# A change to a kernel

A Trainium2 kernel in raw Bass. Each change is traced through the code before it is run; then its result is given, and at the end why.

## The inputs

From the reference program:

~~~python
D_MODEL = 1024
BATCH = 1
SEQ = 256
DEPTH = 2
N_A_LAYERS = DEPTH // 2
N_B_LAYERS = DEPTH - N_A_LAYERS
RMS_EPS = 1e-6
RET_HEADS = D_MODEL // 256
RET_QK_DIM = D_MODEL // RET_HEADS
RET_V_DIM = 2 * D_MODEL // RET_HEADS
RET_IN_WIDTH = 6 * D_MODEL
RET_CHUNK = 128
RET_ROT_BASE = 10000.0
GN_EPS = 1e-6
ATT_HEADS = 16
ATT_HEAD_DIM = D_MODEL // ATT_HEADS
DIL_GROUPS = ((128, 1), (512, 4), (2048, 16))
N_GROUPS = 3
ATT_BLOCK = 128
ROPE_THETA = 500000.0
ROPE_DIMS = ATT_HEAD_DIM // 4
Q_WIDTH = N_GROUPS * ATT_HEADS * ATT_HEAD_DIM
D_FF = 2816
CONV_WIDTH = 3
CTX_LEN = 256
GRID_W = 64
FN_GROUPS = 4
FN_GROUP_DIM = 128
FN_WIDTH = FN_GROUPS * FN_GROUP_DIM
DA_HEADS = 4
DA_HEAD_DIM = 64
DA_V_DIM = 2 * DA_HEAD_DIM
DA_QK_WIDTH = DA_HEADS * 2 * DA_HEAD_DIM
DA_V_WIDTH = DA_HEADS * DA_V_DIM
DA_Q_BLOCK = 128
NA_HEADS = 8
NA_HEAD_DIM = 64
NA_WIDTH = NA_HEADS * NA_HEAD_DIM
NA_ROWS = 8
NA_COLS = 16
NA_Q_BLOCK_W = 16
NA_K_BLOCK_W = 32
ROPE_THETA_2 = 10000.0
def setup_inputs(seed=0):
    out = dict(first_inputs(seed))
    for name, value in second_inputs(seed + 1).items():
        if name != "x":
            out[name + "_2"] = value
    return out
def setup_inputs(seed=0):
    import zlib
    import numpy as np
    out = dict(_drawn_inputs(seed))
    spreads = {}
    factors = {'ret_gn_gain': 2.711,
     'kv_norm': 3.669,
     'norm_ffn_post': 3.246,
     'ffn_conv_b': 3.187,
     'b_ada_2': 3.881,
     'g_mix_2': 8.0,
     'g_ffn_2': 8.0,
     'b_gate_2': 8.0,
     'lam_2': 8.0,
     'subln_g_2': 23.468,
     'rpb_2': 8.0,
     'conv_b_2': 8.0,
     'g_final_2': 8.172}
    for name, (base, spread) in spreads.items():
        noise = np.random.default_rng([zlib.crc32(name.encode()), seed]).standard_normal(out[name].shape)
        drawn = base * np.exp(spread * noise) if base else spread * noise
        out[name] = __import__('jax').numpy.asarray(drawn.astype(out[name].dtype))
    for name, factor in factors.items():
        out[name] = (out[name] * factor).astype(out[name].dtype)
    return out
~~~

## The kernel

This version passes the check below. Parts that the changes do not touch are left out, as marked.

~~~python
import math
from contextlib import ExitStack
import numpy as np
import concourse.bass as bass
from concourse import mybir
F32 = mybir.dt.float32
F32R = mybir.dt.float32r
ALU = mybir.AluOpType
ACT = mybir.ActivationFunctionType
AX = mybir.AxisListType
P = 128
TOK = 256
NT = TOK // P
D = 1024
KD = D // P
BANK = 512
N_BANKS = 8
UNIT = 2048
D_FF = 2816
FF_TILES = D_FF // P
FF_PAIRS = FF_TILES // 2
# ... lines 22 to 27 left out
NA_HEADS = 8
GRID_W, NA_ROWS, NA_COLS = 64, 8, 16
ROWS = TOK // GRID_W
RPB_H, RPB_R = (2 * NA_ROWS - 1) * (2 * NA_COLS - 1), 2 * NA_COLS - 1
# ... lines 32 to 39 left out
def unit_base():
    base, at = {}, 0
    for name, n in unit_counts():
        base[name] = at
        at += n
    return base, at
def column_map():
    at, where = 0, {}
# ... lines 48 to 91 left out
        out.append(np.concatenate([fn(ang), fn(ang)], axis=2).transpose(1, 0, 2).reshape(P, -1))
# ... lines 93 to 107 left out
        halves = []
# ... lines 109 to 111 left out
        out.append(np.concatenate(halves, axis=2).transpose(1, 0, 2).reshape(P, -1))
# ... lines 113 to 118 left out
    def __init__(self, name, sem, step=1):
        self.name, self.sem, self.step, self.count = name, sem, step, {}
        self.counted = False
    def begin(self, do):
        self.do, self.n, self.reached = do, 0, {}
        self.units = self.rounded = self.fills = 0
        self.tail = None
    def mark(self, *events):
        self.n += self.step
        if not self.counted:
            for event in events:
                self.count[event] = self.n
        return self.sem, self.step
    def here(self, event):
        if not self.counted:
            self.count[event] = self.n
    def at(self, event):
        return self.sem, (self.count[event] if self.counted else self.count.get(event, 0))
    def last(self):
        return self.sem, self.n
    def wait_ge(self, sem, value):
        if self.reached.get(id(sem), 0) < value:
            self.reached[id(sem)] = value
            self.do.wait_ge(sem, value)
    def wait_for_all(self, K, event):
        self.wait_ge(*K.pe.at(event))
        self.wait_ge(*K.act.at(event))
        self.wait_ge(*K.dve.at(event))
        self.wait_ge(*K.pool.at(event))
# ... lines 148 to 153 left out
class Split:
    def __init__(self, hi, lo):
        self.hi, self.lo = hi, lo
    def __getitem__(self, key):
        return Split(self.hi[key], self.lo[key])
    def tile(self, k, t):
        return self[:, k, t * P:(t + 1) * P]
class Joined:
    def __init__(self, first, n, rest):
        self.first, self.n, self.rest = first, n, rest
    def tile(self, k, t):
        return self.first.tile(k, t) if k < self.n else self.rest.tile(k - self.n, t)
class Kernel:
# ... lines 167 to 169 left out
    def __init__(self, nc, ctx, dram):
        self.nc, self.dram = nc, dram
        def sb(name, width, dt=F32):
            return ctx.enter_context(nc.sbuf_tensor(name, [P, width], dt))
        def sem(name):
            return ctx.enter_context(nc.semaphore(name))
        def two_views(name, width, here=(F32R, "r"), over=(F32, "f")):
            at = -(-nc.sbuf_base // 32) * 32
            first = sb(f"{name}_{here[1]}", width, here[0])
            return first, nc.alloc_sbuf_tensor_at(f"{name}_{over[1]}", [P, width], over[0], offset=at)
        self.ring_hi = sb("ring_hi", self.SLOTS * UNIT, F32R)
        self.ring_lo, self.ring_raw = two_views("ring_lo", self.SLOTS * UNIT)
# ... lines 182 to 193 stand in the diff
        where, n_cols = column_map()
        self.col_at = where
        self.cols = sb("columns", n_cols)
        self.sums = sb("square_sums", NT * DA_HEADS)[:, :]
        self.keep_cols = sb("lambda_cols", 16)
        self.cond = sb("cond", 16)[:, :]
# ... lines 200 to 202 left out
        self.psum = ctx.enter_context(nc.psum_tensor("acc", [P, N_BANKS, BANK], F32))
        self.pe, self.act, self.dve, self.pool = [Front(n, sem(f"{n}_done")) for n in ("pe", "act", "dve", "pool")]
        self.sp = Front("sp", sem("sp_done"))
        self.w_hi, self.w_lo = sem("weight_hi_rounded"), sem("weight_lo_rounded")
        self.unit_in = [sem(f"unit_in_{i}") for i in range(self.SLOTS)]
        self.dma = {n: Front(n, sem(f"in_{n}"), 16) for n in ("x0", "x1", "hc", "cols", "tab", "tab2", "row", "rpb", "bias0",
# ... lines 209 to 214 stand in the diff
        return self.arena_r[:, offset:offset + width]
    def at(self, offset, width):
        return self.arena[:, offset:offset + width]
    def split_at(self, hi_off, lo_off, n_k):
        v = [self.at_r(o, n_k * TOK).rearrange("p (k t) -> p k t", t=TOK) for o in (hi_off, lo_off)]
        return Split(*v)
# ... lines 221 to 223 left out
    def small(self, key, n=1):
        if key not in self.smalls:
# ... lines 226 to 236 left out
    def raw(self, i):
        base, _ = unit_base()
# ... lines 239 to 243 left out
    def ps(self, key):
        b, n = self.place[key]
        if n == 1:
            return self.psum[:, b, :]
        return self.psum[:, b:b + 2, :].rearrange("p b n -> p (b n)")
def pe_bank(K, pe, key, n=1, bank=None):
    free = K.free_banks
# ... lines 251 to 258 left out
    K.place[key] = (bank, n)
    for b in range(bank, bank + n):
        before = ("free", K.tenant.get(b))
        if before in K.act.count:
            pe.wait_ge(*K.act.at(before))
        if before in K.dve.count:
            pe.wait_ge(*K.dve.at(before))
        K.tenant[b] = key
    return K.ps(key)
def give_bank(K, key):
    b, n = K.place[key]
    K.free_banks += [x for x in range(b, b + n) if x not in K.kept]
# ... lines 271 to 274 left out
    K.kept = banks
def sp_weights(K, sp):
    for i, unit in enumerate(K.order):
# ... lines 278 to 297 left out
def act_unit(K, act, n=1, ahead=None):
    for _ in range(n):
        act.units += 1
        while act.rounded < min(act.units + (K.AHEAD if ahead is None else ahead), len(K.order)):
            act_round(K, act)
def dve_unit(K, dve, n=1, ahead=None):
    for _ in range(n):
        dve.units += 1
        while dve.rounded < min(dve.units + (K.AHEAD if ahead is None else ahead), len(K.order)):
            dve_round(K, dve)
def pe_unit(K, pe, unit):
    i = pe.units
    pe.units += 1
    if not pe.counted:
        K.order.append(unit)
        K.roundings.append(K.roundings[i] + (not K.raw(i)))
    if K.raw(i):
        pe.wait_ge(*K.landed(i))
        return i, K.ring_raw[:, K.slot(i)]
    pe.wait_ge(K.w_lo, K.rounding(i))
    return i, K.unit_tile(i)
def pe_products(pe, out, a, b, start, stop, events=()):
    pe.do.matmul(out, a.hi, b.hi, start=start, stop=False)
    pe.do.matmul(out, a.hi, b.lo, start=False, stop=False)
    end = pe.do.matmul(out, a.lo, b.hi, start=False, stop=stop)
    if events:
        end.then_inc(*pe.mark(*events))
def pe_project(K, pe, s, x, n_k, chunks, ready, behind=None, early=False, between=None, banks=(None, None)):
    for c, units in enumerate(chunks):
        keys = [(s, c, t) for t in range(NT)]
        out = [pe_bank(K, pe, key, 1, bank) for key, bank in zip(keys, banks)]
        for u, unit in enumerate(units):
            i, w = pe_unit(K, pe, unit)
            k_here = min(4, n_k - 4 * u)
            for k in range(k_here):
                kk = 4 * u + k
                pe.wait_ge(*ready(kk))
                for t in range(NT):
# ... lines 336 to 340 left out
                    pe_products(pe, out[t], x.tile(kk, t), w[:, k * BANK:(k + 1) * BANK], kk == 0, kk == n_k - 1, events)
# ... lines 342 to 347 left out
        for key in keys:
            give_bank(K, key)
def pe_wide(K, pe, s, x, n_k, base, ready, behind=None, first=None, between=None):
# ... lines 351 to 353 left out
    for span in spans:
        held = [pe_unit(K, pe, base + u) for u in span]
# ... lines 356 to 358 left out
        for at, (n, k, t) in enumerate(steps):
            i, w = held[n]
            kk = 2 * span[n] + k
            if between and len(span) > 1 and 2 * at == len(steps):
                between()
            pe.wait_ge(*ready(kk))
            for c in range(2):
                events = []
# ... lines 367 to 373 stand in the diff
            first()
        if span[0] == 1:
            if behind:
                behind()
            pe.here((s, "low"))
def pe_turn(K, pe, s, n_k, tile, ready, by_class=False):
    for n, k0 in enumerate(range(0, n_k, 2)):
        key = (s, "T", n)
        ps = pe_bank(K, pe, key)
# ... lines 383 to 397 left out
def act_turn(K, act, s, n_k, out, free=(), scale=None, shift=None, first=0):
    for x in free:
        act.wait_ge(*x)
    for n, k0 in list(enumerate(range(0, n_k, 2)))[first:]:
        key, hi = (s, "T", n), pair(out.hi, k0)
# ... lines 403 to 409 stand in the diff
                if n >= 2:
                    act.wait_ge(*K.dve.at((s, "lo", n - 2)))
                act.do.activation(full[:, HALVES[0]], ps[:, HALVES[0]], ACT.Identity, bias=shift(k0),
                                  scale=scale(k0)).then_inc(*act.mark())
                act.do.activation(full[:, HALVES[1]], ps[:, HALVES[1]], ACT.Identity, bias=shift(k0 + 1),
                                  scale=scale(k0 + 1)).then_inc(*act.mark((s, "full", n), ("free", key)))
                act.wait_ge(*act.last())
            act.do.activation(hi, full, ACT.Copy).then_inc(*act.mark((s, "hi", n)))
        elif scale is not None:
            act.do.activation(hi[:, HALVES[0]], ps[:, HALVES[0]], ACT.Copy, scale=scale(k0)).then_inc(*act.mark())
            act.do.activation(hi[:, HALVES[1]], ps[:, HALVES[1]], ACT.Copy,
                              scale=scale(k0 + 1)).then_inc(*act.mark((s, "hi", n)))
        else:
            act.do.activation(hi, ps, ACT.Copy).then_inc(*act.mark((s, "hi", n)))
def dve_turn(K, dve, s, n_k, out, free=(), scale=None, shift=None, first=0):
    for x in free:
        dve.wait_ge(*x)
    for n, k0 in list(enumerate(range(0, n_k, 2)))[first:]:
# ... lines 428 to 434 stand in the diff
                    dve.wait_ge(*K.act.at((s, "hi", n - 2)))
                    dve.wait_ge(*dve.at((s, "lo", n - 2)))
                dve.do.tensor_scalar(full[:, HALVES[0]], ps[:, HALVES[0]], scale(k0), shift(k0), ALU.mult,
                                     ALU.add).then_inc(*dve.mark())
                dve.do.tensor_scalar(full[:, HALVES[1]], ps[:, HALVES[1]], scale(k0 + 1), shift(k0 + 1), ALU.mult,
                                     ALU.add).then_inc(*dve.mark((s, "full", n), ("free", key)))
                dve.wait_ge(*dve.last())
            dve.wait_ge(*K.act.at((s, "hi", n)))
            dve.do.tensor_tensor(lo, full, hi.bitcast(F32), ALU.subtract).then_inc(*dve.mark((s, "lo", n)))
# ... lines 444 to 451 left out
            dve.do.tensor_tensor(lo, ps, hi.bitcast(F32), ALU.subtract).then_inc(*dve.mark((s, "lo", n), ("free", key)))
EPSILONS = (D * EPS, EPS, P * SUBLN_EPS)
def dve_root(K, dve, key, n=1):
# ... lines 455 to 458 left out
def act_root(K, act, key, total, eps, ready):
    n = total.shape[1]
    act.wait_ge(*K.pool.at("epsilons"))
    act.wait_ge(*ready)
    act.do.activation(K.small((key, "root"), n), total, ACT.Sqrt,
                      bias=K.eps[:, EPSILONS.index(eps):EPSILONS.index(eps) + 1]).then_inc(*act.mark((key, "root")))
def act_warm(K, act, function):
# ... lines 466 to 475 stand in the diff
    dve.do.tensor_tensor_reduce(out=xn[:, 0, :], in0=src[:, 0, :], in1=src[:, 0, :], scale=1.0, scalar=0.0, op0=ALU.mult,
                                op1=ALU.add, accum_out=K.small((s, "total", 0))).then_inc(*dve.mark((s, "square", 0)))
    for t in range(NT):
        r = dve_root(K, dve, (s, t))
        dve.wait_ge(*dve.last())
        for x in ready[t]:
# ... lines 482 to 488 stand in the diff
                      accum_out=K.small((s, "total", 1))).then_inc(*act.mark((s, "square", 1)))
    for t in range(NT):
# ... lines 491 to 497 stand in the diff
def everyone(K, event):
    return [K.pe.at(event), K.act.at(event), K.dve.at(event), K.pool.at(event)]
def pool_row(K, pool, s, src):
    pool.wait_for_all(K, (s, "start"))
    pool.do.dma_start(K.row, src.unsqueeze(0).to_broadcast([P, D])).then_inc(*K.dma["row"].mark((s, "row")))
ADA_GROUPS = 3
def act_cond(K, act):
    act.wait_ge(*K.dma["cols"].at("cols"))
    act.do.activation(K.cond, K.col("cond", 0, 16), ACT.Silu).then_inc(*act.mark("cond"))
def pe_fill(K, pe, count=1):
    base, _ = unit_base()
    for _ in range(count):
        group, k = divmod(pe.fills, KD)
        key = ("ada", group)
        ps = K.ps(key) if k else pe_bank(K, pe, key)
# ... lines 513 to 522 left out
def act_fill(K, act, count=1, ahead=None):
    act_unit(K, act, count, ahead)
    act.fills += count
def dve_fill(K, dve, count=1, ahead=None):
    for _ in range(count):
# ... lines 528 to 540 left out
def pe_tail(K, pe):
    group, pe.tail = pe.tail, None
    if group is None:
        return
    key = ("ada_T", group)
    ps = pe_bank(K, pe, key)
    pe.wait_ge(*K.dve.at(("rows", group)))
    both = K.ident.rearrange("p (c r) -> p c r", r=32)[:, :, 0:2]
    for j in range(4):
        ins = pe.do.matmul(ps[:, 8 * j:8 * j + 8], K.cond_rows[:, j * P:(j + 1) * P], both, start=True, stop=True)
    ins.then_inc(*pe.mark(("full", key)))
    give_bank(K, key)
# ... lines 553 to 557 left out
    key = ("ada_T", group)
    d = K.mod[:, l, 16 * g:16 * g + 16, :]
    dve.wait_ge(*K.pe.at(("full", key)))
    bias = K.col("b_ada", 48 * l + 16 * g, 16).rearrange("p (c j) -> p j c", j=4).unsqueeze(3).to_broadcast([P, 4, 4, 2])
# ... lines 562 to 564 left out
        part, name = (1, "g_mix") if g == 0 else (4, "g_ffn")
# ... lines 566 to 584 left out
        key = (s, "w", t, c)
# ... lines 586 to 597 left out
        key, y = (s, "w", t, c), scratch[:, D + c * BANK:D + (c + 1) * BANK]
# ... lines 599 to 614 left out
def dve_own_norm(K, dve, s, n, src, t, free, gain=None):
    xn, right = normed(K), slice(BANK, D)
# ... lines 617 to 620 left out
    dve.do.tensor_tensor_reduce(out=xn[:, t, right], in0=src[:, t, right], in1=src[:, t, right], scale=1 / D, scalar=EPS,
                                op0=ALU.mult, op1=ALU.add, accum_out=K.small((n, "rest", t))).then_inc(*dve.mark(((n, t), "rest")))
# ... lines 623 to 625 left out
        cols = slice(c * BANK, (c + 1) * BANK)
        if gain is None:
            dve.do.tensor_scalar(xn[:, t, cols], src[:, t, cols], r, None, ALU.mult).then_inc(*dve.mark((n, "xn", t), (n, "xn", t, c)))
# ... lines 629 to 632 left out
    xn = normed(K)
    keys = [(n, "T", i) for i in range(KD // 2)]
# ... lines 635 to 642 left out
    for key in keys:
# ... lines 644 to 648 left out
def pe_close_own(K, pe, s, n, x, n_k, base, ready, behind=None):
    pe_wide(K, pe, s, x, n_k, base, ready, behind)
    for t in range(NT):
        for key in wide_keys(s, t):
# ... lines 653 to 659 left out
        for key in wide_keys(s, t):
# ... lines 661 to 664 left out
def act_wide_units(K, act, s, n_k, behind=None, first=None, ahead=None):
# ... lines 666 to 673 left out
def dve_wide_units(K, dve, s, n_k, behind=None, first=None, ahead=None):
# ... lines 675 to 683 left out
def act_follow_own(K, act, s, n, src, scale, shift=None, columns=()):
# ... lines 685 to 687 left out
def dve_follow_own(K, dve, s, n, src, scale, shift=None, columns=()):
# ... lines 689 to 698 left out
def ff_tile(f, j):
    return 2 * j + f % 2 + (FF_TILES if f >= 2 else 0)
def pe_ffn_up(K, pe, s, base, ready, behind):
    for j in range(FF_PAIRS):
        keys = [(s, "up", j, side) for side in range(2)]
# ... lines 704 to 717 left out
        for key in keys:
# ... lines 719 to 726 left out
        cb, _ = ff_buffers(K, j)
# ... lines 728 to 733 left out
                              bias=bias(ff_tile(f, j)), scale=weight(tap, ff_tile(f, j))).then_inc(*act.mark((s, "tap", j, f // 2)))
# ... lines 735 to 737 left out
    cb, fb = ff_buffers(K, j)
# ... lines 739 to 749 left out
        cb, _ = ff_buffers(K, j)
# ... lines 751 to 765 left out
    cb, fb = ff_buffers(K, j)
# ... lines 767 to 772 left out
        dve.do.tensor_tensor(fb, cb[:, 0:BANK], cb[:, BANK:2 * BANK], ALU.mult).then_inc(*dve.mark((s, "gated", j)))
    else:
        key = (s, "up", j, 1)
        dve.wait_ge(*K.pe.at(("full", key)))
        dve.do.tensor_tensor(fb, cb[:, 0:BANK], K.ps(key), ALU.mult).then_inc(*dve.mark((s, "gated", j), ("free", key)))
    halves = act_halves(K)
# ... lines 779 to 783 left out
ADD_SCRATCH = 16384
CAUSAL_TAPS, CENTRED_TAPS = ((2, 0), (1, -1), (0, -2)), ((1, 0), (0, -1), (2, 1))
# ... lines 786 to 788 left out
    base, _ = unit_base()
    s = f"ffn1_{l}"
    pe.here((s, "start"))
    def behind(j):
        pe_tail(K, pe)
        if j in up1_fills(l):
            pe_fill(K, pe)
# ... lines 796 to 803 left out
def pe_close_other(K, pe, s, n, x, n_k, base, ready, first=None):
    def before():
        pe_tail(K, pe)
        pe.here((s, "begin"))
    def between():
        if n:
            pe_norm_turn(K, pe, n)
    pe_wide(K, pe, s, x, n_k, base, ready, before, first, between)
    for t in range(NT):
        for key in wide_keys(s, t):
            give_bank(K, key)
# ... lines 815 to 819 left out
    bias, weight = conv1(K, l)
    def behind(j):
        if j in up1_fills(l):
            act_fill(K, act)
    act_ffn_up(K, act, s, 1, 2, bias, weight, ACT.Gelu_apprx_tanh, behind)
    act.here((s, "down"))
    scratch = K.at(ADD_SCRATCH, 2 * D)
# ... lines 827 to 840 left out
    _, weight = conv1(K, l)
    def behind(j):
        dve_tail(K, dve)
        if j in up1_fills(l):
            dve_fill(K, dve)
    dve_ffn_up(K, dve, s, 1, CAUSAL_TAPS[1:], weight, behind)
    dve.here((s, "down"))
    scratch = K.at(ADD_SCRATCH, 2 * D)
# ... lines 849 to 866 left out
def act_close_other(K, act, s, n, n_k, follow, add, first=None):
# ... lines 868 to 878 left out
def dve_close_other(K, dve, s, n, n_k, follow, add, first=None):
# ... lines 880 to 891 left out
    def __init__(self, K, l, s, part, ready):
        self.src, self.l, self.s, self.part, self.ready = (K.hc if s else K.x), l, s, part, ready
    def columns(self, K):
        return [K.dve.at(("mod", self.l, self.part)), K.dve.at(("mod", self.l, self.part + 1))]
    def scale(self, K):
        return lambda k: K.mod[:, self.l, 8 * (self.part + 1) + k, self.s:self.s + 1]
    def shift(self, K):
        return lambda k: K.mod[:, self.l, 8 * self.part + k, self.s:self.s + 1]
# ... lines 900 to 912 left out
    ps = pe_bank(K, pe, key)
# ... lines 914 to 918 left out
def act_flip_chunk(K, act, key, dst, event, scale=1.0):
# ... lines 920 to 923 left out
    base, _ = unit_base()
# ... lines 925 to 934 left out
        key = (s, "scores", h)
        ps = pe_bank(K, pe, key)
# ... lines 937 to 965 left out
    def behind(c):
        pe_tail(K, pe)
        if c:
            turn_z(c - 1)
    pe_project(K, pe, (s, "g"), K.aT, KD, [[u0 + 16 + 2 * c, u0 + 17 + 2 * c] for c in range(4)], lo_ready(K, a), behind)
    pe.here((s, "down"))
    def last():
        pe_tail(K, pe)
        turn_z(3)
# ... lines 975 to 995 left out
    free = [K.pe.at(("full", (s, "values", RET_HEADS - 1, NT - 1)))]
# ... lines 997 to 1008 left out
    scratch = K.at(ADD_SCRATCH, 2 * D)
# ... lines 1010 to 1037 left out
                dve.do.tensor_tensor(by_tile(tb), by_tile(K.ps(key)), cs[1], ALU.mult).then_inc(*dve.mark(("free", key)))
# ... lines 1039 to 1042 left out
        key = (s, "scores", h)
# ... lines 1044 to 1049 left out
        key = (s, "values", h, t)
# ... lines 1051 to 1065 left out
    free = [K.pe.at(("full", (s, "values", RET_HEADS - 1, NT - 1)))]
# ... lines 1067 to 1080 left out
    scratch = K.at(ADD_SCRATCH, 2 * D)
# ... lines 1082 to 1110 left out
    at = DIL_WIDTH * (2 * (n % 2) + x)
    return (K.hc_flat, K.tab, K.row)[n // 2][:, at:at + DIL_WIDTH]
def dil_mask(K, t):
    at = DIL_MASK + DIL_WIDTH * t
# ... lines 1115 to 1120 left out
    base, _ = unit_base()
# ... lines 1122 to 1145 left out
        keys = [(s, "scores", i, x) for x in range(2)]
        ps = [pe_bank(K, pe, key) for key in keys]
        pe.wait_ge(*K.act.at((s, "k", 5, 1)))
        for g, (at, width) in enumerate(zip(DIL_AT, DIL_WIDTHS)):
# ... lines 1150 to 1213 left out
    def values(c):
        for t in range(NT):
            key = ((s, "v", c), 0, t)
            act.wait_ge(*K.pe.at(("full", key)))
            act.do.activation(v[:, t, c * BANK:(c + 1) * BANK], K.ps(key), ACT.Copy).then_inc(*act.mark(("free", key), (s, "v", c, t)))
# ... lines 1219 to 1354 left out
GATE_BIAS = 2048
RPB_SPAN = (ROWS - 1) * RPB_R + GRID_W
# ... lines 1357 to 1397 left out
    def bias(self, K, p, x):
        return K.at(NEAR_BIAS + 1024 * (p % 2) + 512 * x, 512)
# ... lines 1400 to 1469 left out
    def values(n):
        t, h = A.items[n]
        key = (s, "o", t)
        ps = pe_bank(K, pe, key, 1, O_BANKS[t]) if h == 0 else K.ps(key)
        pe.wait_ge(*K.act.at((s, "pT", n)))
        pe.wait_ge(*K.act.at((s, "v", 1)))
        for j in range(n_kt):
            vv = A.keys[j // NT][1][:, j % NT, h * P:(h + 1) * P]
            ins = pe.do.matmul(ps[:, h * P:(h + 1) * P], A.pT(K, n)[:, j * P:(j + 1) * P], vv, start=j == 0, stop=j == n_kt - 1)
        ins.then_inc(*pe.mark(("full", key), (s, "values", n)))
# ... lines 1480 to 1728 left out
def gate_of(l, part, ctx):
    return ("row", l, part, ctx)
def gate_rows(K, l, part, ctx):
    return K.dram["gate_rows"][l, part // 3, ctx]
def pool_keep_rows(K, pool, l, part):
    group = ADA_GROUPS * l + part // 2
    pool.wait_ge(*K.dve.at(("rows", group)))
    for n in range(2):
        at = 32 * (2 * (part % 2) + n)
        pool.do.dma_start(K.dram["gate_rows"][l, part // 3, :, n * BANK:(n + 1) * BANK],
                          K.cond_rows[at:at + 2, :]).then_inc(*K.dma["kept"].mark(("kept", group)))
def pool_gate_row(K, pool, l, part, ctx):
    s = gate_of(l, part, ctx)
    bias = K.at(GATE_BIAS, D)
    pool.here((s, "begin"))
    pool.wait_for_all(K, (s, "begin"))
    pool.do.dma_start(bias, K.dram["b_ada"][l, part * D:(part + 1) * D].unsqueeze(0).to_broadcast([P, D])).then_inc(
        *K.dma["row"].mark())
    pool.wait_ge(*K.dma["kept"].at(("kept", ADA_GROUPS * l + part // 2)))
    pool.do.dma_start(K.row, gate_rows(K, l, part, ctx).unsqueeze(0).to_broadcast([P, D])).then_inc(
# ... lines 1749 to 1760 stand in the diff
        dve.wait_ge(*dve.last())
        dve.do.tensor_tensor(xo, xo, y, ALU.add).then_inc(*dve.mark((s, "x", t), (s, "x", t, c)))
# ... lines 1763 to 1766 left out
def pe_mix(K, pe, l, ctx, a, n):
    base, _ = unit_base()
    s, only_kv = mix_tag(l, ctx), ctx and l == DEPTH - 1
    pe.here((s, "start"))
    ready = lo_ready(K, a)
# ... lines 1772 to 2087 left out
def conv2(K, l):
    return (lambda tile: K.col("conv2_b", 44 * l + tile)), (lambda k, tile: K.col("conv2_w", (3 * l + k) * 44 + tile))
# ... lines 2090 to 2095 left out
    def behind(j):
        pe_tail(K, pe)
        if j == 0:
            pe_modulation(K, pe, l, 5)
            pe.here((row, "begin"))
        if up2_fill(l, j):
            pe_fill(K, pe)
# ... lines 2103 to 2111 left out
    def behind(j):
        if j == 0:
            act_modulation(K, act, l, 5)
            act.here((row, "begin"))
        if up2_fill(l, j):
            act_fill(K, act)
# ... lines 2118 to 2122 left out
def dve_ffn2(K, dve, l, ctx, n, follow):
    s, row = ffn2_tag(l, ctx), gate_of(l, 5, ctx)
    dve.here((s, "start"))
    _, weight = conv2(K, l)
    def behind(j):
        dve_tail(K, dve)
        if j == 0:
            dve_modulation(K, dve, l, 5)
            dve.here((row, "begin"))
        if up2_fill(l, j):
            dve_fill(K, dve)
    dve_ffn_up(K, dve, s, 2, CENTRED_TAPS[1:], weight, behind)
    dve.here((s, "down"))
    for part in close_parts(s):
        dve_modulation(K, dve, *part)
    def add(t):
        dve_add_gated(K, dve, s, row, K.hc if ctx else K.x, t, [dve.at((s, "x", 0))] if t else everyone(K, (s, "down")))
# ... lines 2140 to 2145 stand in the diff
    act_own_norm(K, act, s, "y", K.x, t, everyone(K, (s, "down")))
def dve_output(K, dve, s, t):
    dve.wait_ge(*K.dma["row"].at("g_final"))
    dve_own_norm(K, dve, s, "y", K.x, t, everyone(K, (s, "down")), K.hc_flat[:, 0:D])
def pool_ffn2(K, pool, l, ctx):
    s = ffn2_tag(l, ctx)
    pool.here((s, "start"))
    pool_gate_row(K, pool, l, 5, ctx)
    if (l, ctx) == (0, 0):
        pool_keep_rows(K, pool, 1, 2)
    for event in ("down", "begin", "low"):
        pool.here((s, event))
# ... lines 2158 to 2190 left out
def sp_program(K, sp, out):
    sp.do.dma_start(K.x[:, 0, :], K.dram["x"][0, 0:P, :]).then_inc(*K.dma["x0"].mark("x0"))
    sp_weights(K, sp)
    for t in range(NT):
        for c in range(2):
            cols = slice(c * BANK, (c + 1) * BANK)
            sp.wait_ge(*K.dve.at(("y", "xn", t, c)))
            sp.do.dma_start(out[0, t * P:(t + 1) * P, cols], normed(K)[:, t, cols]).then_inc(*K.dma["out"].mark(("out", t)))
    sp.wait_ge(*K.dma["out"].at(("out", NT - 1)))
def pe_program(K, pe):
# ... lines 2201 to 2204 left out
    pe_dilated(K, pe, "n_dil", "n_ffn1_1")
    pe.here("block2")
    pe_ffn1(K, pe, 1, "n_ffn1_1", "n_mix_0_ctx")
# ... lines 2208 to 2215 stand in the diff
def act_program(K, act):
    f = follows(K)
    act.warms = 0
    act.do.dma_start(K.x[:, 1, :], K.dram["x"][0, P:2 * P, :]).then_inc(*K.dma["x1"].mark("x1"))
    act.do.dma_start(K.cols[:, :], K.dram["cols"]).then_inc(*K.dma["cols"].mark("cols"))
    act.wait_ge(*K.pool.at("ident"))
    act.do.activation(K.ident_r, K.ident_plain, ACT.Copy).then_inc(*act.mark("ident"))
    act_norm(K, act, "n_ret", K.x, [[K.dma["x0"].at("x0")], [K.dma["x1"].at("x1")]], [])
    act_round(K, act)
    act.wait_ge(*K.dma["cols"].at("cols"))
# ... lines 2226 to 2229 left out
    act_dilated(K, act, "n_dil", "n_ffn1_1", f["dil"])
    act.here("block2")
    act_ffn1(K, act, 1, "n_mix_0_ctx", f["ffn1_1"])
# ... lines 2233 to 2240 stand in the diff
def dve_program(K, dve):
    f = follows(K)
    dve_norm(K, dve, "n_ret", K.x, [[K.dma["x0"].at("x0")], [K.dma["x1"].at("x1")]], [])
    dve_round(K, dve)
    dve.wait_ge(*K.dma["cols"].at("cols"))
# ... lines 2246 to 2248 left out
    dve_dilated(K, dve, "n_dil", "n_ffn1_1", f["dil"])
    dve.here("block2")
    dve_ffn1(K, dve, 1, "n_mix_0_ctx", f["ffn1_1"])
# ... lines 2252 to 2259 stand in the diff
def pool_program(K, pool):
    pool.do.memset(K.ident_plain, 0.0).then_inc(*pool.mark())
    pool.wait_ge(*pool.last())
    pool.do.affine_select(out=K.ident_plain, in_=K.ident_plain, compare_op=ALU.not_equal, fill=1.0, base=0, pattern=[[-1, P]],
# ... lines 2264 to 2275 left out
    pool.do.dma_start(K.hc, K.dram["ctx"].rearrange("b (t p) d -> p (b t) d", p=P)).then_inc(*K.dma["hc"].mark("hc"))
    pool_ffn1(K, pool, 1)
    pool.here("lambdas")
    pool.wait_for_all(K, "lambdas")
    pool.do.dma_start(K.at(LAMBDAS, 512), K.dram["lam"].rearrange("l a d -> (l a d)").unsqueeze(0).to_broadcast([P, 512])).then_inc(
# ... lines 2281 to 2288 stand in the diff
    pool.do.dma_start(K.hc_flat[:, 0:D], K.dram["g_final"].unsqueeze(0).to_broadcast([P, D])).then_inc(*K.dma["row"].mark("g_final"))
    pool_ffn2(K, pool, 1, 0)
def begin(K, pe, act, dve, pool, sp):
    K.begin()
# ... lines 2293 to 2296 left out
def build(nc, dram, out):
    with ExitStack() as ctx:
# ... lines 2299 to 2311 left out
        def _(e):
# ... lines 2313 to 2346 left out
def kernel(**inputs):
# ... lines 2348 to 2379 left out
    dram = {k[3:]: nc.dram_tensor(k, v.shape, F32, kind="ExternalInput").ap() for k, v in arrays.items()}
    dram["gate_rows"] = nc.dram_tensor("gate_rows", (DEPTH, 2, 2, D), F32, kind="Internal").ap()
# ... lines 2382 to 2385 left out
~~~

## The check

Each version is built for the chip and then run in the instruction-level simulator with its race detector on. The run must end, and the outputs must be finite and agree with the reference within bounds. A version can fail by a data race, a semaphore race, a deadlock, NaN or inf, wrong values, a read of memory that it has not written, or a refusal by the build. The simulator fills memory that was never written with NaN and refuses most reads of bytes that still belong to an earlier tile. The race detector takes semaphore waits and drains, with what follows from them, as order. Queue order serves between TensorE's matmuls and transposes, except in the row-tile case below; on another engine it does not order a compute instruction's write after an earlier compute instruction's read, whatever the distance. It also counts as data races, when nothing orders them, two engines on one PSUM bank and 32-partition quadrant, reads included; two matmuls from different row tiles of one tiling mode into one bank and quadrant; and two Pool instructions in which different Q7 cores both read or both write the same 16 partitions, the cores being counted from each operand's start partition. A wait on an engine's compute instruction covers its earlier compute instructions. Most reads of SBUF or PSUM bytes last written under another tensor's name are refused, padding included.

## Change 1, to the kernel above

~~~diff
--- before.py
+++ after.py
@@ -182,12 +182,16 @@
         self.x = sb("x_res", NT * D)[:, :].rearrange("p (t d) -> p t d", t=NT)
         self.hc_flat = sb("ctx_res", NT * D)[:, :]
         self.hc = self.hc_flat.rearrange("p (t d) -> p t d", t=NT)
-        aT_hi, self.aT_plain = two_views("aT_hi", KD * TOK)
-        self.aT = Split(aT_hi[:, :].rearrange("p (k t) -> p k t", t=TOK),
-                        sb("aT_lo", KD * TOK, F32R)[:, :].rearrange("p (k t) -> p k t", t=TOK))
+        aT_at = -(-nc.sbuf_base // 32) * 32
+        self.aT = Split(*[x.rearrange("p (k t) -> p k t", t=TOK) for x in
+                          self.two_halves(sb("aT", 2 * KD * TOK, F32R))])
         self.row = sb("gain_row", D)[:, :]
         self.tab_r, self.tab = two_views("tables", max(TAB1_W, TAB2_W))
+        stride = (-(-nc.sbuf_base // 32) * 32 - aT_at) // 4
         self.arena_r, self.arena = two_views("arena", 18432)
+        both = nc.alloc_sbuf_tensor_at("aT_two", [P, 2 * stride], F32R, offset=aT_at)
+        self.aT_two = both[:, :].rearrange("p (s n) -> p s n", s=2)[:, :, 0:2 * KD * TOK].rearrange(
+            "p s (h k t) -> p h k s t", h=2, t=TOK)
         self.ident_r, self.ident_plain = [x[:, :] for x in two_views("ident", P)]
         self.ident = self.ident_r.bitcast(F32)
         self.cond_rows = sb("cond_rows", BANK)[:, :]
@@ -209,6 +213,10 @@
                                                              "bias1", "lam", "kept", "out")}
         self.place, self.smalls, self.small_at = {}, {}, self.WARMS
         self.order, self.roundings = [], [0]
+    @staticmethod
+    def two_halves(x):
+        n = KD * TOK
+        return x[:, 0:n], x[:, n:2 * n]
     def begin(self):
         self.free_banks, self.tenant, self.kept = list(range(N_BANKS)), {}, ()
     def at_r(self, offset, width):
@@ -367,7 +375,7 @@
                 if kk == n_k - 1:
                     events.append(("full", (s, "w", t, c)))
                 if k == 1 and t == NT - 1 and c == 1:
-                    events.append(("unit", i))
+                    events += [("unit", i), (s, "taken", span[n])]
                 pe_products(pe, out[t][c], x.tile(kk, t), w[:, k * D + c * BANK:k * D + (c + 1) * BANK], kk == 0, kk == n_k - 1,
                             events)
         if span[0] == 0 and first:
@@ -403,7 +411,7 @@
         act.wait_ge(*K.pe.at(("full", key)))
         ps = K.ps(key)
         if shift is not None:
-            full = K.at(2048 + (n % 2) * 2 * TOK, 2 * TOK)
+            full = K.at(norm_at(s) + 2048 + (n % 2) * 2 * TOK, 2 * TOK)
             if n % 2:
                 act.wait_ge(*K.dve.at((s, "full", n)))
             else:
@@ -428,7 +436,7 @@
         key, hi, lo = (s, "T", n), pair(out.hi, k0), pair(out.lo, k0)
         ps = K.ps(key) if key in K.place else None
         if shift is not None:
-            full = K.at(2048 + (n % 2) * 2 * TOK, 2 * TOK)
+            full = K.at(norm_at(s) + 2048 + (n % 2) * 2 * TOK, 2 * TOK)
             if n % 2:
                 dve.wait_ge(*K.pe.at(("full", key)))
                 if n >= 2:
@@ -466,10 +474,12 @@
     act.wait_ge(*K.act.at("ident"))
     act.do.activation(K.stat[:, act.warms:act.warms + 1], K.ident[:, 0:1], function).then_inc(*act.mark())
     act.warms += 1
-def normed(K):
-    return K.at(0, NT * D).rearrange("p (t d) -> p t d", t=NT)
+def norm_at(s):
+    return 12288 if s == "n_ffn2_0_lat" else 0
+def normed(K, s=None):
+    return K.at(norm_at(s), NT * D).rearrange("p (t d) -> p t d", t=NT)
 def dve_norm(K, dve, s, src, ready, free):
-    xn = normed(K)
+    xn = normed(K, s)
     K.small((s, "total", 0)), K.small((s, "total", 1))
     for x in list(ready[0]) + list(free):
         dve.wait_ge(*x)
@@ -482,7 +492,7 @@
             dve.wait_ge(*x)
         dve.do.tensor_scalar(xn[:, t, :], src[:, t, :], r, math.sqrt(D), ALU.mult, ALU.mult).then_inc(*dve.mark((s, "xn", t)))
 def act_norm(K, act, s, src, ready, free):
-    xn = normed(K)
+    xn = normed(K, s)
     for x in list(ready[1]) + list(free):
         act.wait_ge(*x)
     act.do.activation(xn[:, 1, :], src[:, 1, :], ACT.Square,
@@ -491,7 +501,7 @@
         added = act.at((s, "square", 1)) if t else K.dve.at((s, "square", 0))
         act_root(K, act, (s, t), K.small((s, "total", t)), D * EPS, added)
 def pe_norm_turn(K, pe, s, n_s=None):
-    xn = normed(K)
+    xn = normed(K, s)
     pe_turn(K, pe, n_s or s, KD, lambda t, k: xn[:, t, k * P:(k + 1) * P], lambda t: [K.dve.at((s, "xn", t))], s == "n_dil")
 def lo_ready(K, s):
     return lambda k: K.dve.at((s, "lo", k // 2))
@@ -1749,12 +1759,12 @@
         *K.dma["row"].mark((s, "loaded")))
     pool.wait_ge(*K.dma["row"].at((s, "loaded")))
     pool.do.tensor_tensor(K.row, K.row, bias, ALU.add).then_inc(*pool.mark((s, "row")))
-def dve_add_gated(K, dve, s, row, res, t, free):
+def dve_add_gated(K, dve, s, row, res, t, free, scratch=None):
     for x in free:
         dve.wait_ge(*x)
     dve.wait_ge(*K.pool.at((row, "row")))
     for c in range(2):
-        key, y = (s, "w", t, c), K.at(BIAS + c * BANK, BANK)
+        key, y = (s, "w", t, c), K.at((BIAS if scratch is None else scratch) + c * BANK, BANK)
         xo = res[:, t, c * BANK:(c + 1) * BANK]
         dve.wait_ge(*K.pe.at(("full", key)))
         dve.do.tensor_tensor(y, K.ps(key), K.row[:, c * BANK:(c + 1) * BANK], ALU.mult).then_inc(*dve.mark(("free", key)))
@@ -2140,6 +2150,262 @@
         if not n:
             dve_output(K, dve, s, t)
     dve_close_other(K, dve, s, n, FF_TILES, follow, add)
+JOINT = "ffn2_0"
+JOINT_TAGS = ("ffn2_0_ctx", "ffn2_0_lat")
+JOINT_H, JOINT_TMP, JOINT_Y = 4096, 15360, 3072
+JOINT_PARTS = [(0, 2), (1, 3)]
+def joint_aT(K):
+    return [K.aT, K.split_at(0, KD * TOK, KD)]
+def joint_h(K):
+    return K.at(JOINT_H, 2 * FF_TILES * TOK).rearrange("p (f s t) -> p f s t", s=2, t=TOK)
+def joint_tmp(K, m):
+    return K.at(JOINT_TMP + 1024 * (m % 3), 1024)
+def joint_fills(j):
+    return 2 if j < 8 else 0
+class JointHalves:
+    def __init__(self, K, stream):
+        self.K, self.stream = K, stream
+    def place(self, u):
+        at = JOINT_TMP + 1024 * ((FF_PAIRS * self.stream + u + 1) % 3)
+        return Split(self.K.at_r(at, BANK), self.K.at_r(at + BANK, BANK))
+    def tile(self, k, t):
+        return self.place(k // 2)[:, k % 2 * TOK + t * P:k % 2 * TOK + (t + 1) * P]
+def joint_ready(K, stream):
+    return lambda k: K.dve.at((JOINT, "lo", stream, k // 2))
+def pe_joint_first(K, pe, held, stream, ready, between):
+    keys = [(JOINT, "first", stream, side) for side in range(2)]
+    out = [pe_bank(K, pe, key) for key in keys]
+    for kk in range(KD):
+        (i, w), k = held[kk // 4], kk % 4
+        if kk == 6:
+            between()
+        pe.wait_ge(*ready(kk))
+        for f in range(4):
+            events = []
+            if kk == KD - 1 and f % 2:
+                events.append(("full", keys[f // 2]))
+            if stream and k == 3 and f == 3:
+                events.append(("unit", i))
+            pe_products(pe, out[f // 2][:, (f % 2) * TOK:(f % 2 + 1) * TOK], w[:, k * BANK + f * P:k * BANK + (f + 1) * P],
+                        joint_aT(K)[stream][:, kk, :], kk == 0 and f % 2 == 0, kk == KD - 1 and f % 2 == 1, events)
+    for key in keys:
+        give_bank(K, key)
+def pe_joint(K, pe, a, b, n):
+    base, _ = unit_base()
+    s = JOINT
+    pe.here((s, "start"))
+    both = Split(K.aT_two[:, 0, :, :, :], K.aT_two[:, 1, :, :, :])
+    def behind(j):
+        pe_tail(K, pe)
+        pe_fill(K, pe, joint_fills(j))
+    held = [pe_unit(K, pe, base["up2_0"] + u) for u in range(2)]
+    pe_joint_first(K, pe, held, 0, lo_ready(K, a), lambda: pe_norm_turn(K, pe, b))
+    behind(0)
+    pe_joint_first(K, pe, held, 1, lo_ready(K, b), lambda: None)
+    for j in range(1, FF_PAIRS):
+        keys = {f: (s, "up", j, f) for part in JOINT_PARTS for f in part}
+        out = {}
+        for u in range(2):
+            i, w = pe_unit(K, pe, base["up2_0"] + 2 * j + u)
+            for k in range(4):
+                kk = 4 * u + k
+                for f, key in keys.items():
+                    if kk == 0:
+                        out[f] = pe_bank(K, pe, key).rearrange("p (s t) -> p s t", s=2)
+                    events = []
+                    if kk == KD - 1:
+                        events.append(("full", key))
+                    if k == 3 and f == 3:
+                        events.append(("unit", i))
+                    pe_products(pe, out[f], w[:, k * BANK + f * P:k * BANK + (f + 1) * P], both[:, kk, :, :], kk == 0,
+                                kk == KD - 1, events)
+        for key in keys.values():
+            give_bank(K, key)
+        behind(j)
+    pe.here((s, "down"))
+    for stream, tag in enumerate(JOINT_TAGS):
+        pe.here((gate_of(0, 5, 1 - stream), "begin"))
+        pe_close_other(K, pe, tag, n if stream else None, JointHalves(K, stream), FF_TILES, base["down2_0"], joint_ready(K, stream))
+def act_joint_gate(K, act, m):
+    g = joint_tmp(K, m)[:, 0:BANK]
+    act.wait_ge(*K.dve.at((JOINT, "conv", m, 0)))
+    act.do.activation(g, g, ACT.Silu).then_inc(*act.mark((JOINT, "gate", m)))
+def act_joint_first(K, act, stream):
+    bias, weight = conv2(K, 0)
+    cb = joint_tmp(K, stream)
+    for f in range(4):
+        key = (JOINT, "first", stream, f // 2)
+        act.wait_ge(*K.pe.at(("full", key)))
+        act.do.activation(cb[:, f * TOK:(f + 1) * TOK], K.ps(key)[:, (f % 2) * TOK:(f % 2 + 1) * TOK], ACT.Identity,
+                          bias=bias(ff_tile(f, 0)), scale=weight(1, ff_tile(f, 0))).then_inc(*act.mark((JOINT, "tap", stream, f // 2)))
+    act_joint_gate(K, act, stream)
+def joint_part(j, x):
+    return 2 * j + x
+def act_joint_taps(K, act, j, x):
+    bias, weight = conv2(K, 0)
+    m = joint_part(j, x)
+    cb = joint_tmp(K, m)
+    if m >= 3:
+        act.wait_ge(*K.dve.at((JOINT, "gated", m - 3)))
+    for side, f in enumerate(JOINT_PARTS[x]):
+        key = (JOINT, "up", j, f)
+        act.wait_ge(*K.pe.at(("full", key)))
+        act.do.activation(cb[:, side * BANK:(side + 1) * BANK], K.ps(key), ACT.Identity, bias=bias(ff_tile(f, j)),
+                          scale=weight(1, ff_tile(f, j))).then_inc(*act.mark((JOINT, "tap", m, side)))
+def joint_pair(K, stream, u):
+    return joint_h(K)[:, 2 * u:2 * u + 2, stream, :]
+def two_tiles(x):
+    return x.rearrange("p (k t) -> p k t", t=TOK)
+def act_joint_cut(K, act, n):
+    if n >= 2 * FF_PAIRS:
+        return
+    stream, u = divmod(n, FF_PAIRS)
+    if n < 3:
+        act.wait_ge(*K.dve.at((JOINT, "gated", 2 * FF_PAIRS - 3 + n)))
+    else:
+        act.wait_ge(*K.pe.at((JOINT_TAGS[(n - 3) // FF_PAIRS], "taken", (n - 3) % FF_PAIRS)))
+    act.wait_ge(*K.dve.at((JOINT, "gated", joint_part(u, 1))))
+    act.do.activation(two_tiles(JointHalves(K, stream).place(u).hi), joint_pair(K, stream, u),
+                      ACT.Copy).then_inc(*act.mark((JOINT, "hi", stream, u)))
+def act_joint_units(K, act, stream, behind):
+    s = JOINT_TAGS[stream]
+    for u in range(FF_PAIRS):
+        act_unit(K, act, 1)
+        if u == 1:
+            act.here((s, "begin"))
+            behind()
+            act.here((s, "low"))
+        act_joint_cut(K, act, FF_PAIRS * stream + u + 3)
+def act_joint(K, act, b, inside, n, follow):
+    s = JOINT
+    act.here((s, "start"))
+    act.wait_for_all(K, (s, "start"))
+    act_norm(K, act, b, inside.src, inside.ready(K), [])
+    act_turn(K, act, b, KD, joint_aT(K)[1], inside.columns(K), inside.scale(K), inside.shift(K))
+    act_unit(K, act, 2)
+    act_joint_first(K, act, 0)
+    act_fill(K, act, joint_fills(0))
+    act_joint_first(K, act, 1)
+    for j in range(1, FF_PAIRS):
+        act_unit(K, act, 2)
+        if j == FF_PAIRS - 1:
+            act_joint_cut(K, act, 0)
+        act_joint_taps(K, act, j, 0)
+        act_joint_taps(K, act, j, 1)
+        act_joint_gate(K, act, joint_part(j, 0))
+        if j == FF_PAIRS - 1:
+            act_joint_cut(K, act, 1)
+        act_joint_gate(K, act, joint_part(j, 1))
+        act_fill(K, act, joint_fills(j))
+    act.here((s, "down"))
+    act.here((gate_of(0, 5, 1), "begin"))
+    act_joint_cut(K, act, 2)
+    act_joint_units(K, act, 0, lambda: None)
+    act.here((gate_of(0, 5, 0), "begin"))
+    tag = JOINT_TAGS[1]
+    act_joint_units(K, act, 1, lambda: act_norm(K, act, n, follow.src, follow.ready(K), everyone(K, (tag, "begin"))))
+    act_turn(K, act, n, KD, K.aT, everyone(K, (tag, "low")) + follow.columns(K), follow.scale(K), follow.shift(K))
+def dve_joint_taps(K, dve, ps, buf, tile, key, m, side):
+    _, weight = conv2(K, 0)
+    for i, (k, sh) in enumerate(CENTRED_TAPS[1:]):
+        d, x = [v.rearrange("p (s t) -> p s t", t=TOK) for v in (buf, ps)]
+        d = d[:, :, max(0, -sh):TOK - max(0, sh)]
+        if i:
+            dve.wait_ge(*dve.last())
+        dve.do.scalar_tensor_tensor(d, x[:, :, max(0, sh):TOK - max(0, -sh)], weight(k, tile), d, ALU.mult,
+                                    ALU.add).then_inc(*dve.mark(("free", key), (JOINT, "conv", m, side)))
+def dve_joint_first(K, dve, stream):
+    cb = joint_tmp(K, stream)
+    for f in range(4):
+        key, cols = (JOINT, "first", stream, f // 2), slice((f % 2) * TOK, (f % 2 + 1) * TOK)
+        dve.wait_ge(*K.act.at((JOINT, "tap", stream, f // 2)))
+        dve_joint_taps(K, dve, K.ps(key)[:, cols], cb[:, f * TOK:(f + 1) * TOK], ff_tile(f, 0), key, stream, f // 2)
+    dve.wait_ge(*K.act.at((JOINT, "gate", stream)))
+    dve.wait_ge(*dve.last())
+    dve.do.tensor_tensor(joint_pair(K, stream, 0), two_tiles(cb[:, 0:BANK]), two_tiles(cb[:, BANK:2 * BANK]),
+                         ALU.mult).then_inc(*dve.mark((JOINT, "gated", stream)))
+def dve_joint_conv(K, dve, j, x):
+    m = joint_part(j, x)
+    for side, f in enumerate(JOINT_PARTS[x]):
+        key = (JOINT, "up", j, f)
+        dve.wait_ge(*K.act.at((JOINT, "tap", m, side)))
+        dve_joint_taps(K, dve, K.ps(key), joint_tmp(K, m)[:, side * BANK:(side + 1) * BANK], ff_tile(f, j), key, m, side)
+def dve_joint_gate(K, dve, j, x):
+    m = joint_part(j, x)
+    cb = joint_tmp(K, m)
+    dve.wait_ge(*K.act.at((JOINT, "gate", m)))
+    dve.wait_ge(*dve.at((JOINT, "conv", m, 1)))
+    out = joint_h(K)[:, m, :, :]
+    dve.do.tensor_tensor(out, two_tiles(cb[:, 0:BANK]), two_tiles(cb[:, BANK:2 * BANK]),
+                         ALU.mult).then_inc(*dve.mark((JOINT, "gated", m)))
+def dve_joint_cut(K, dve, n):
+    if n >= 2 * FF_PAIRS:
+        return
+    stream, u = divmod(n, FF_PAIRS)
+    halves = JointHalves(K, stream).place(u)
+    dve.wait_ge(*K.act.at((JOINT, "hi", stream, u)))
+    dve.do.tensor_tensor(two_tiles(halves.lo), joint_pair(K, stream, u), two_tiles(halves.hi.bitcast(F32)),
+                         ALU.subtract).then_inc(*dve.mark((JOINT, "lo", stream, u)))
+def dve_joint_units(K, dve, stream, behind):
+    s = JOINT_TAGS[stream]
+    for u in range(FF_PAIRS):
+        dve_unit(K, dve, 1)
+        if u == 1:
+            dve_tail(K, dve)
+            dve.here((s, "begin"))
+            behind()
+            dve.here((s, "low"))
+        dve_joint_cut(K, dve, FF_PAIRS * stream + u + 3)
+def dve_joint(K, dve, b, inside, n, follow):
+    s = JOINT
+    dve.here((s, "start"))
+    dve.wait_for_all(K, (s, "start"))
+    dve_norm(K, dve, b, inside.src, inside.ready(K), [])
+    dve_turn(K, dve, b, KD, joint_aT(K)[1], inside.columns(K), inside.scale(K), inside.shift(K))
+    dve_unit(K, dve, 2)
+    dve_joint_first(K, dve, 0)
+    dve_tail(K, dve)
+    dve_fill(K, dve, joint_fills(0))
+    dve_joint_first(K, dve, 1)
+    for j in range(1, FF_PAIRS):
+        last = j == FF_PAIRS - 1
+        dve_unit(K, dve, 2)
+        if last:
+            dve_joint_cut(K, dve, 0)
+        dve_joint_conv(K, dve, j, 0)
+        if not last:
+            dve_joint_conv(K, dve, j, 1)
+        dve_joint_gate(K, dve, j, 0)
+        if last:
+            dve_joint_cut(K, dve, 1)
+            dve_joint_conv(K, dve, j, 1)
+        dve_joint_gate(K, dve, j, 1)
+        dve_tail(K, dve)
+        dve_fill(K, dve, joint_fills(j))
+    dve.here((s, "down"))
+    dve.here((gate_of(0, 5, 1), "begin"))
+    dve_joint_cut(K, dve, 2)
+    dve_joint_units(K, dve, 0, lambda: None)
+    for t in range(NT):
+        dve_add_gated(K, dve, JOINT_TAGS[0], gate_of(0, 5, 1), K.hc, t,
+                      [dve.at((JOINT_TAGS[0], "x", 0))] if t else everyone(K, (s, "down")), JOINT_Y)
+    dve.here((gate_of(0, 5, 0), "begin"))
+    tag = JOINT_TAGS[1]
+    dve_joint_units(K, dve, 1, lambda: dve_norm(K, dve, n, follow.src, follow.ready(K), everyone(K, (tag, "begin"))))
+    add = lambda t: dve_add_gated(K, dve, tag, gate_of(0, 5, 0), K.x, t, [dve.last()], JOINT_Y)
+    dve_turn(K, dve, n, 4, K.aT, everyone(K, (tag, "low")) + follow.columns(K), follow.scale(K), follow.shift(K))
+    add(0)
+    dve_turn(K, dve, n, KD, K.aT, [], follow.scale(K), follow.shift(K), 2)
+    add(1)
+def pool_joint(K, pool):
+    s = JOINT
+    pool.here((s, "start"))
+    pool_keep_rows(K, pool, 1, 2)
+    pool.here((s, "down"))
+    for stream, tag in enumerate(JOINT_TAGS):
+        pool_gate_row(K, pool, 0, 5, 1 - stream)
+        for event in ("begin", "low"):
+            pool.here((tag, event))
 def act_output(K, act, s, t):
     if t == 0:
         act_warm(K, act, ACT.Sqrt)
@@ -2208,8 +2474,7 @@
     pe.here("lambdas")
     pe_mix(K, pe, 0, 1, "n_mix_0_ctx", "n_mix_0_lat")
     pe_mix(K, pe, 0, 0, "n_mix_0_lat", "n_ffn2_0_ctx")
-    pe_ffn2(K, pe, 0, 1, "n_ffn2_0_ctx", "n_ffn2_0_lat")
-    pe_ffn2(K, pe, 0, 0, "n_ffn2_0_lat", "n_mix_1_ctx")
+    pe_joint(K, pe, "n_ffn2_0_ctx", "n_ffn2_0_lat", "n_mix_1_ctx")
     pe_mix(K, pe, 1, 1, "n_mix_1_ctx", "n_mix_1_lat")
     pe_mix(K, pe, 1, 0, "n_mix_1_lat", "n_ffn2_1_lat")
     pe_ffn2(K, pe, 1, 0, "n_ffn2_1_lat", None)
@@ -2233,8 +2498,7 @@
     act.here("lambdas")
     act_mix(K, act, 0, 1, "n_mix_0_lat", f["mix_0_ctx"])
     act_mix(K, act, 0, 0, "n_ffn2_0_ctx", f["mix_0_lat"])
-    act_ffn2(K, act, 0, 1, "n_ffn2_0_lat", f["ffn2_0_ctx"])
-    act_ffn2(K, act, 0, 0, "n_mix_1_ctx", f["ffn2_0_lat"])
+    act_joint(K, act, "n_ffn2_0_lat", f["ffn2_0_ctx"], "n_mix_1_ctx", f["ffn2_0_lat"])
     act_mix(K, act, 1, 1, "n_mix_1_lat", f["mix_1_ctx"])
     act_mix(K, act, 1, 0, "n_ffn2_1_lat", f["mix_1_lat"])
     act_ffn2(K, act, 1, 0, None, None)
@@ -2252,8 +2516,7 @@
     dve.here("lambdas")
     dve_mix(K, dve, 0, 1, "n_mix_0_lat", f["mix_0_ctx"])
     dve_mix(K, dve, 0, 0, "n_ffn2_0_ctx", f["mix_0_lat"])
-    dve_ffn2(K, dve, 0, 1, "n_ffn2_0_lat", f["ffn2_0_ctx"])
-    dve_ffn2(K, dve, 0, 0, "n_mix_1_ctx", f["ffn2_0_lat"])
+    dve_joint(K, dve, "n_ffn2_0_lat", f["ffn2_0_ctx"], "n_mix_1_ctx", f["ffn2_0_lat"])
     dve_mix(K, dve, 1, 1, "n_mix_1_lat", f["mix_1_ctx"])
     dve_mix(K, dve, 1, 0, "n_ffn2_1_lat", f["mix_1_lat"])
     dve_ffn2(K, dve, 1, 0, None, None)
@@ -2281,8 +2544,7 @@
         *K.dma["lam"].mark("lam"))
     pool_mix(K, pool, 0, 1)
     pool_mix(K, pool, 0, 0)
-    pool_ffn2(K, pool, 0, 1)
-    pool_ffn2(K, pool, 0, 0)
+    pool_joint(K, pool)
     pool_mix(K, pool, 1, 1)
     pool_mix(K, pool, 1, 0)
     pool_keep_rows(K, pool, 1, 5)
~~~

### Trace

1. Hunks in order.
- Allocation: `aT_hi`, `aT_lo` and the view `aT_plain` give way to one F32R tensor `aT` of 4096 words. A further F32R tensor `aT_two` is placed at `aT_at` with width `2 * stride`. `two_halves` is added.
- `pe_wide`: adds a `"taken"` event.
- Turns and norms: `norm_at(s)` moves the scratch to 12288 for `n_ffn2_0_lat`.
- `dve_add_gated`: gets a scratch argument.
- The joint FFN for PE, Act, DVE and Pool: arena 0..4096 for the second stream, `JOINT_H` 4096, `JOINT_TMP` 15360, `JOINT_Y` 3072.
- The four programs call the joint form in place of two `ffn2` calls.

2. Geometry of `aT_two`. `stride` is the word distance from `aT` to `arena_r`. Slice s=0 with 0:4096 is exactly `aT`: hi 0..2047, lo 2048..4095. Slice s=1 is arena 0..4095, and `joint_aT(K)[1]` is `split_at(0, 2048, 8)`, hi 0 and lo 2048. The h, k, s, t order therefore addresses the right bytes. The extent `2 * stride` reaches over row, tables and the front of the arena, but the slice skips row and tables. Later dimensions step inside a partition, which the Trainium skill's SBUF page requires. Geometry closes.

3. Arena budget. `joint_h` takes 22*512 = 11264 words from 4096 and ends at 15360. `joint_tmp` has three blocks of 1024 and ends at 18432, the arena's width. The lat norm takes 12288..14335, its `full` buffers 14336..15359. The first h tile in that area is m=16 at 4096+8192 = 12288, part of j=8, long after the turn whose result feeds stream 1 of j=0. No overlap in time.

4. Temporary ring, run by hand. Part m uses slot m%3, and `act_joint_taps` waits `("gated", m - 3)`. m=0 and m=1 are the two streams of j=0, m=2 is first at slot 2, m=3 waits gated 0. At the end m=20 has slot 2 and m=21 slot 0. Cut n uses slot (n+1)%3: cut 0 slot 1 after gated 19, cut 1 slot 2 after gated 20, cut 2 slot 0 after gated 21. Cut 3 waits `taken` 0 of the ctx stream. Cut 11 has stream 1, u=0, slot 0, and waits `taken` 8, whose slot is (8+1)%3 = 0. Reuse is ordered.

5. Does the shared bank of `pe_joint_first` lose an accumulation? f=0 has start at kk=0; f=1 has start False and disjoint columns 256..511. The first start clears the whole bank's bits, so f=1 overwrites on its first product and adds later, as the Trainium skill's PSUM page describes for two groups on disjoint columns. Act and DVE on one bank: `"tap", stream, f // 2` keeps the later count, so DVE waits for both activations of the bank. `("free", key)` likewise keeps the last DVE tap. Closed.

6. The joint j≥1 groups: one key per f, N = 2*256 = 512 fp32, one bank. Bank use is four per j out of eight. The convolution taps run on `"p (s t)"` with each stream cut separately at its edges, so no token crosses streams. DVE waits on its own first tap before the second writes the same buffer. Closed.

7. Close phase. The gate bias goes to 2048..3071 and y to 3072..4095, both over the second stream's lo half. Pool's `wait_for_all` on the gate row's begin and DVE's `everyone(K, (s, "down"))` come after PE's last joint product. The second gate row begins after DVE's two ctx adds. `act_turn` and `dve_turn` for the next norm write the `full` buffers at 2048..3071 only behind `everyone(K, (tag, "low"))`, and Pool marks `low` after its row add. Ordered. The internals of `pe_wide`'s spans and of the weight ring's `SLOTS` are left out, so a ring stall cannot be judged.

8. Who writes the bytes of each new name? `aT` is written by `act_turn` (hi) and `dve_turn` (lo) through `K.aT`, and read by `joint_aT(K)[0]` under the same name. Arena 0..4095 is written through `at_r`, under `arena_r`, and read so by `pe_joint_first` for stream 1. h is written and read through `K.at`. The cut halves are written and read through `at_r`, and DVE reads `halves.hi.bitcast(F32)`, which keeps the name.

9. `aT_two` remains. Its only use is `both = Split(K.aT_two[:, 0, :, :, :], K.aT_two[:, 1, :, :, :])` in `pe_joint`, passed as the moving operand `both[:, kk, :, :]`. Is there any instruction whose output is `aT_two`? The turns take `joint_aT(K)[1]` and `K.aT`; neither is derived from `aT_two`. It is a separate tensor made by `alloc_sbuf_tensor_at("aT_two", ...)`, not a bitcast or slice of `aT` or `arena_r`. So at j=1, u=0, k=0, f=0 the first product reads hi k=0 for s=0, last written under `aT`, and for s=1, last written under `arena_r`. The check refuses most reads of bytes last written under another tensor's name.

10. Can a route avoid that read? `for j in range(1, FF_PAIRS)` always runs, ten trips, and every product in it reads `both`. Semaphore order does not alter the name that last wrote the bytes. The read is reached on every schedule, once stream 1's `first` has ended.

11. Other removed name: `self.aT_plain` has no printed user; omitted lines cannot be checked. The transposes read `normed(K, s)` through `K.at`, the name the norm writes.

12. Weighing. Ring reuse, banks, accumulation flags and scratch overlaps close. The certain fault is the first matmul through `aT_two`, whose bytes belong to `aT` and `arena_r`. The forecast is a refusal at that read, before any output value could be compared. The remaining doubt is whether the builder itself objects to an F32R operand with no writer under its name, or tolerates the alias.

Verdict before the run: it reads memory that it has not written, or goes out of bounds (chance of passing: 17 in 100).

### Result

The version read memory that it had not written, or went out of bounds.

~~~text
RuntimeError: Attempt to read data for sbuf tensor aT_two_52 (id: 17) accessed memory that's potentially conflicting with
  - aT (line 173, 
~~~

## Trying a fix

Step 9 found this fault: `aT_two_52` with id 17 is the operand read in `pe_joint`, and `aT`, line 173, the first conflicting name before the message is cut. Both streams' operand halves must be written and read through `aT_two`; renaming them keeps the 512-column products.

~~~diff
--- before.py
+++ after.py
@@ -184,6 +184,5 @@
         self.hc = self.hc_flat.rearrange("p (t d) -> p t d", t=NT)
         aT_at = -(-nc.sbuf_base // 32) * 32
-        self.aT = Split(*[x.rearrange("p (k t) -> p k t", t=TOK) for x in
-                          self.two_halves(sb("aT", 2 * KD * TOK, F32R))])
+        sb("aT", 2 * KD * TOK, F32R)
         self.row = sb("gain_row", D)[:, :]
         self.tab_r, self.tab = two_views("tables", max(TAB1_W, TAB2_W))
@@ -193,4 +192,5 @@
         self.aT_two = both[:, :].rearrange("p (s n) -> p s n", s=2)[:, :, 0:2 * KD * TOK].rearrange(
             "p s (h k t) -> p h k s t", h=2, t=TOK)
+        self.aT = Split(*[self.aT_two[:, h, :, 0, :] for h in range(2)])
         self.ident_r, self.ident_plain = [x[:, :] for x in two_views("ident", P)]
         self.ident = self.ident_r.bitcast(F32)
@@ -2156,5 +2156,5 @@
 JOINT_PARTS = [(0, 2), (1, 3)]
 def joint_aT(K):
-    return [K.aT, K.split_at(0, KD * TOK, KD)]
+    return [K.aT, Split(*[K.aT_two[:, h, :, 1, :] for h in range(2)])]
 def joint_h(K):
     return K.at(JOINT_H, 2 * FF_TILES * TOK).rearrange("p (f s t) -> p f s t", s=2, t=TOK)
~~~

Both streams' turns then write `aT_two`, at unchanged addresses and with the `aT` reservation kept, so every operand read matches its writer. Later printed arena users rewrite bytes 0..4095 words before reading them. The risks are a left-out reader of those arena words, a check that also counts the row and tables stepped over between the slices, and a second fault in the joint code, since the first wide product never ran. The outlook is favourable but not certain. Chance of passing: 72 in 100.

The patched version passed the check.

The run confirms that one name for writers and readers satisfies the simulator's check; the patched version was not run on a chip. Addresses, instructions and waits stay as they were, so the patch only quiets the check. It gives up no part of the change. `two_halves` is left without a printed user and could go. The forecast's "bytes 0..4095 words" should read words 0..4095 of the arena.

## Why change 1 failed

The rule comes from the check: most reads of bytes last written under another tensor's name are refused, whatever the waits say. A tensor placed by `alloc_sbuf_tensor_at` is such another name, while a slice, a rearrange or a bitcast keeps its tensor's name. Before the change, the two streams were two `pe_ffn2` calls, and no printed view lay over both the `K.aT` halves and the arena.

Only the checker objects. Before j=1, `pe_joint_first` has already waited on `lo_ready` for all k of both streams, so the wide products read finished data. The chip was not run.

The trace in hindsight. The forecast was right, by the real cause. Steps 9 and 10 decided it, and both hold. Step 7 left the spans of `pe_wide` and the weight ring open because lines are left out, and step 11 did the same for users of `aT_plain`. The patched version's pass settles both for the simulator, since it leaves those lines as they were. The failing run settles step 12's doubt: the builder does not object, and the simulator does not tolerate the alias.

To carry over. When a change adds a view by `alloc_sbuf_tensor_at` over existing tensors to read them as one operand, check that the bytes of each region it reads were last written, before that read, through that same tensor.
